# Transformer block: two attention kinds, layer norms and product-key experts

A Trainium2 kernel in Tile, and a series of changes to it. Each change is traced through the code, then its result is given.

After projections, two kinds of attention and a layer norm, the kernel routes each token to product-key experts. Token blocks 0 and 1 fetch their expert rows by `gather` on GpSimd into the "g" and "g2" rings, and `gather_use` consumes them on VectorE. Blocks 2 and 3 compute all 128 expert chunks: `h_part` and `gelu` give hidden values, `g_mm` builds gates from one-hots, and `y_mm` accumulates in PSUM. The first LEAD chunks run ahead, eight `h_part` parts each, before and between the `g_mm` steps, and their `us` tiles share the four "w" slots of `wst`. Under `with tc.manual_schedule():` each engine issues in code order; the Trainium skill's PSUM page states that the VectorE, ScalarE and GpSimd queues are strict FIFO and that matmuls start in program order, while tracked tile accesses order the engines against each other.

## The inputs

The reference program's inputs, by name, type and shape:

~~~text
x: float32 [1, 512, 1024]
w_in: float32 [1, 1024, 3072]
w_out: float32 [1, 1024, 1024]
ln1_g: float32 [1, 1024]
ln1_b: float32 [1, 1024]
peer_wq: float32 [1, 1024, 2048]
peer_sub_keys: float32 [1, 8, 2, 128, 128]
peer_u: float32 [1, 16384, 1024]
peer_v: float32 [1, 16384, 1024]
ln2_g: float32 [1, 1024]
ln2_b: float32 [1, 1024]
~~~

## The kernel

This version passes the check below.

~~~python
from contextlib import ExitStack
from itertools import cycle
import numpy as np
import concourse.bass as bass
import concourse.tile as tile
from concourse import mybir
from concourse._compat import with_exitstack
F32 = mybir.dt.float32
F32R = mybir.dt.float32r
BF16 = mybir.dt.bfloat16
I32 = mybir.dt.int32
U32 = mybir.dt.uint32
AF = mybir.ActivationFunctionType
OP = mybir.AluOpType
AX = mybir.AxisListType
PSUM = bass.MemoryType.PSUM
P = 128
S = 512
D = 1024
KD = D // P
NT = S // P
HD = 64
NH = 8
PH = 8
TOPK = 16
NSEL = PH * TOPK
ALPHA = float(np.float32(2.0 ** 0.25))
EPS = 1e-5
NEG = -1.0e30
FMIN = -3.0e38
CUTS = [16, 8, 5, 4, 3, 2, 2, 2] + [1] * 8
OFFS = [sum(CUTS[:i]) for i in range(16)]
NCAND = sum(CUTS)
def make_consts():
    half = 8
    inv_freq = (np.float32(500000.0) ** (-np.arange(half, dtype=np.float32) * np.float32(2.0) / np.float32(16))).astype(np.float32)
    ang = np.arange(S, dtype=np.float32)[:, None] * inv_freq[None, :]
    c, s_ = np.cos(ang), np.sin(ang)
    cs = np.concatenate([c, c, -s_, s_], axis=1).astype(np.float32)
    cs = np.ascontiguousarray(cs.reshape(NT, P, 32).transpose(1, 0, 2))
    t = np.arange(P)[:, None]
    s = np.arange(P)[None, :]
    blocks = []
    for delta in range(NT - 1, -1, -1):
        d = delta * P + t - s
        mult = ((d >= 0) & (d <= 128)).astype(np.float64) + ((d >= 0) & (d % 4 == 0)) + ((d >= 0) & (d % 16 == 0))
        with np.errstate(divide="ignore"):
            blocks.append(np.where(mult > 0, -np.log(mult), -NEG))
    mask_a = np.concatenate(blocks, axis=1).astype(np.float32)
    mask_b = np.where(t < s, 0.0, NEG).astype(np.float32)
    tri = np.where(t >= s, -1.0, 0.0).astype(np.float32)
    offs = np.array(OFFS, np.float32)
    doff = np.diff(np.array([0] + OFFS, np.float32))
    iota = np.arange(16, dtype=np.float32)
    small = np.concatenate([offs, doff, iota, np.arange(P, dtype=np.float32)])
    small = np.ascontiguousarray(np.broadcast_to(small[None, :], (P, 48 + P)).astype(np.float32))
    return {"c_cs": cs, "c_maska": mask_a, "c_maskb": mask_b, "c_tri": tri, "c_small": small,
            "c_ident": np.eye(P, dtype=np.float32)}
PARTS = (0,), (1, 2, 3)
SPAN = slice(0, P), slice(P, S)
ND = S - 2 * P
GRP = 16
NG32 = ND // GRP
CG = 8
TG = 4
LEAD = 32
KT = 6
MIXB = (2, 1, 2)
PRE0 = 40
HSTEP = 3
GSTEP = 24
GBUF = 3
GB1, GB2 = 5, 4
NG = 4 * P
GEND = P - 8
WBUF = 4
GST = 64
MAGIC = 12582912.0
PRE = 2 * P - 8
@with_exitstack
def build(ctx, nc, tc, a):
    def open_pool(stack, name, side, bufs=1, space=None):
        kw = {"space": space} if space is not None else {}
        return stack.enter_context(tc.tile_pool(name=name, bufs=bufs, side=side, **kw))
    const = open_pool(ctx, "const", "left")
    keep = open_pool(ctx, "keep", "left")
    ps_h = open_pool(ctx, "ps_h", "left", 2, PSUM)
    front = ctx.enter_context(ExitStack())
    ps_f = open_pool(front, "ps_f", "right", 1, PSUM)
    gat = open_pool(ctx, "gat", "right")
    rqs = ExitStack()
    rp = open_pool(rqs, "rp", "right")
    xsp = open_pool(rqs, "xsp", "right")
    wsp = open_pool(rqs, "wsp", "right")
    rq = open_pool(rqs, "rq", "right")
    wst = open_pool(ctx, "wst", "left", 2)
    qs = ExitStack()
    qkv = open_pool(qs, "qkv", "left")
    work = open_pool(qs, "work", "left", 2)
    qws = ExitStack()
    qw = open_pool(qws, "qw", "left")
    def high(pool, src, shape, nm, bufs=2):
        hi = pool.tile(shape, F32R, name=nm + "h", bufs=bufs)
        lo = pool.tile(shape, F32R, name=nm + "l", bufs=bufs)
        nc.scalar.activation(hi, src, AF.Copy)
        return hi, lo
    def low(src, parts):
        nc.vector.tensor_sub(parts[1], src, parts[0].bitcast(F32))
    def mm3(ps, ah, al, bh, bl, first, last, **kw):
        nc.tensor.matmul(ps, ah, bh, start=first, stop=False, **kw)
        nc.tensor.matmul(ps, ah, bl, start=False, stop=False, **kw)
        nc.tensor.matmul(ps, al, bh, start=False, stop=last, **kw)
    def wload(src, shape):
        w = wst.tile(shape, F32, name="w", bufs=WBUF)
        nc.sync.dma_start(w, src)
        parts = high(wsp, w, shape, "w")
        low(w, parts)
        return parts
    def bank(nm):
        return (ps_h if nm == "h" else ps_f).tile([P, 512], F32, name=nm, bufs={"h": 2, "mm": 3}.get(nm, 1))
    def half_stats(r, st, i):
        nc.vector.bn_stats(st[:, i], r[:, i * 512:(i + 1) * 512])
    def stats_tile():
        return keep.tile([P, 2, 6], F32, name="st", bufs=4)
    def stats(st):
        mv = keep.tile([P, 2], F32, name="mv", bufs=2)
        nc.vector.bn_aggr(mv, st.rearrange("p a b -> p (a b)"))
        w = keep.tile([P, 4], F32, name="lw", bufs=2)
        nc.vector.tensor_scalar_add(w[:, 0:1], mv[:, 1:2], EPS)
        nc.scalar.activation(w[:, 1:2], w[:, 0:1], AF.Ln)
        nc.scalar.activation(w[:, 2:3], w[:, 1:2], AF.Exp, scale=-0.5)
        nc.vector.tensor_mul(w[:, 3:4], w[:, 2:3], w[:, 2:3])
        nc.vector.tensor_mul(w[:, 3:4], w[:, 3:4], w[:, 0:1])
        nc.vector.tensor_scalar(w[:, 3:4], w[:, 3:4], -0.5, 1.5, op0=OP.mult, op1=OP.add)
        nc.vector.tensor_mul(w[:, 2:3], w[:, 2:3], w[:, 3:4])
        return mv, w[:, 2:3]
    def transpose4(src):
        tr = bank("tr").rearrange("p (j t) -> p j t", j=4)
        for j in range(4):
            nc.tensor.transpose(tr[:, j], src[:, j * P:(j + 1) * P], ident)
        return tr
    nc.scalar.preload_act_table_set("natural_log_exp_and_others")
    ones = const.tile([P, 1], F32, name="ones")
    nc.vector.memset(ones, 1.0)
    x2 = keep.tile([P, NT, D], F32, name="x2")
    gate0 = keep.tile([P, NSEL], F32, name="gate0")
    eidx = keep.tile([P, NSEL], I32, name="eidx")
    hg = keep.tile([P, NSEL], F32, name="hg")
    gate1 = keep.tile([P, NSEL], F32, name="gate1")
    eidx1 = keep.tile([P, NSEL], I32, name="eidx1")
    hg1 = keep.tile([P, NSEL], F32, name="hg1")
    gd = tc.dram_tile([P, P // CG, NG32 - 1, CG, GRP], F32, name="gd")
    xh = xsp.tile([P, KD, S], F32R, name="x2h")
    xl = xsp.tile([P, KD, S], F32R, name="x2l")
    x0f = xsp.tile([P, KD, P], F32, name="x0f")
    kA = qkv.tile([P, 4, S], F32, name="kA")
    kB = qkv.tile([P, 4, S], F32, name="kB")
    qA, qB = {}, {}
    v = qkv.tile([P, NT, D], F32, name="v")
    ident = const.tile([P, P], F32, name="c_ident")
    cs = const.tile([P, NT, 32], F32, name="c_cs")
    small = const.tile([P, 48 + P], F32, name="c_small")
    iota = small[:, 48:]
    def xs(tb, k):
        sl = slice(tb * P, (tb + 1) * P)
        return xh[:, k, sl], xl[:, k, sl]
    def xm(pair, k):
        return xh[:, k, SPAN[pair]], xl[:, k, SPAN[pair]]
    def um(ps, n):
        return ps.rearrange("p (b t) -> p b t", b=n)
    def load_x(pair, k):
        t = qw.tile([P, 3 * P], F32, name="xt", bufs=2)[:, :P * len(PARTS[pair])]
        nc.sync.dma_start(t, a["xT"][:, k, SPAN[pair]])
        return t
    def split_x(pair, k, t):
        h, l = xm(pair, k)
        nc.scalar.activation(h, t, AF.Copy)
        nc.vector.tensor_sub(l, t, h.bitcast(F32))
    def rotary(q, tb):
        c_ = cs[:, tb, None, :]
        t1 = qw.tile([P, NH, 16], F32, name="t1")
        t2 = qw.tile([P, NH, 16], F32, name="t2")
        nc.vector.tensor_mul(t1, q[:, :, 0:16], c_[:, :, 0:16].to_broadcast([P, NH, 16]))
        nc.vector.tensor_mul(t2[:, :, 0:8], q[:, :, 8:16], c_[:, :, 16:24].to_broadcast([P, NH, 8]))
        nc.vector.tensor_mul(t2[:, :, 8:16], q[:, :, 0:8], c_[:, :, 24:32].to_broadcast([P, NH, 8]))
        nc.vector.tensor_add(q[:, :, 0:16], t1, t2)
    def turn(q, dst):
        tr = bank("tr").rearrange("p (j t) -> p j t", j=4)
        for j in range(4):
            nc.tensor.transpose(tr[:, j], q[:, 2 * j:2 * j + 2].rearrange("p h d -> p (h d)"), ident)
        nc.scalar.activation(dst, tr, AF.Copy)
    def project_in(pair):
        tbs = PARTS[pair]
        n = len(tbs)
        for g, (kind, dst, scale) in enumerate((("rot", kA, 1.0), ("tok", 0, 1.0), ("rot", qA, -0.125), ("t", kB, 1.0),
                                                ("tok", 512, 1.0), ("t", qB, 0.125))):
            if isinstance(dst, dict):
                dst[pair] = qkv.tile([P, 4, n * P], F32, name=f"q{'AB'[dst is qB]}{pair}")
                dst = dst[pair]
            elif kind != "tok":
                dst = dst[:, :, SPAN[pair]]
            pst = None if kind == "t" and pair else [bank("mm") for _ in range(n)]
            wd, kn = (256, 4) if kind == "t" else (512, 2)
            for i in range(4):
                ch, kq = (i // 2, i % 2) if kind == "t" else (0, i)
                src = a["w_in"][g, i].rearrange("p (k c) -> p k c", k=kn)
                if g == 0:
                    w = wst.tile([P, 2, 512], F32, name="w", bufs=WBUF)
                    wh, wl = (wsp.tile([P, 2, 512], F32R, name=n_, bufs=2) for n_ in ("wh", "wl"))
                    xt = []
                    for k in range(2):
                        (nc.scalar if pair == 0 else nc.sync).dma_start(w[:, k], src[:, k])
                        xt.append(load_x(pair, 2 * kq + k))
                    for k in range(2):
                        nc.scalar.activation(wh[:, k], w[:, k], AF.Copy)
                        split_x(pair, 2 * kq + k, xt[k])
                        low(w[:, k], (wh[:, k], wl[:, k]))
                else:
                    wh, wl = wload(src, [P, kn, wd])
                if kind == "t" and pair and kq == 0:
                    pst = [bank("mm") for _ in range(2)]
                for k in range(kn):
                    kk = kn * kq + k
                    if kind == "t" and pair:
                        for j in range(2):
                            sl = slice(j * P, (j + 1) * P)
                            mm3(pst[j][:, :n * P], wh[:, k, sl], wl[:, k, sl], *xm(pair, kk), kk == 0, kk == KD - 1)
                    else:
                        for t in range(n):
                            mm3(pst[t][:, ch * wd:(ch + 1) * wd], *xs(tbs[t], kk), wh[:, k], wl[:, k], kk == 0, kk == KD - 1)
                if kind == "t" and pair and kq == 1:
                    for j in range(2):
                        nc.scalar.activation(dst[:, 2 * ch + j], pst[j][:, :n * P], AF.Copy, scale=scale)
                yield
            if pair == 0 and g == 0:
                for t, n_ in ((ident, "c_ident"), (cs, "c_cs"), (small, "c_small")):
                    nc.gpsimd.dma_start(t, a[n_])
            if kind == "tok":
                for t in range(n):
                    nc.scalar.activation(v[:, tbs[t], dst:dst + 512], pst[t], AF.Copy)
            elif kind == "rot" or pair == 0:
                for t in range(n):
                    q = qw.tile([P, NH, HD], F32, name="q", bufs=2)
                    nc.scalar.activation(q.rearrange("p h d -> p (h d)"), pst[t], AF.Copy, scale=scale)
                    if kind == "rot":
                        rotary(q, tbs[t])
                    turn(q, dst[:, :, t * P:(t + 1) * P])
    def heads_a(tb, done):
        n = (tb + 1) * P
        nm = work.tile([P, NH], F32, name="nm", bufs=3)
        z = work.tile([P, NH], F32, name="z", bufs=3)
        rz = work.tile([P, NH], F32, name="rz", bufs=3)
        po = bank("h")
        for h in range(NH):
            rows = slice((h % 2) * 64, (h % 2) * 64 + 64)
            ps = bank(next(tags))
            nc.tensor.matmul(ps[:, :n], qA[tb > 0][rows, h // 2, max(tb - 1, 0) * P:max(tb, 1) * P], kA[rows, h // 2, :n], start=True, stop=True)
            s_ = work.tile([P, 512], F32, name="su", bufs=4)
            nc.vector.tensor_tensor_reduce(s_[:, :n], ps[:, :n], maska[:, (3 - tb) * P:], 1.0, 3.0e38,
                                           op0=OP.add, op1=OP.min, accum_out=nm[:, h:h + 1])
            nc.scalar.activation(s_[:, :n], s_[:, :n], AF.Exp, bias=nm[:, h:h + 1], scale=-1.0, accum_out=z[:, h:h + 1])
            tr = ps.rearrange("p (b t) -> p b t", b=4)
            for kb in range(tb + 1):
                nc.tensor.transpose(tr[:, kb], s_[:, kb * P:(kb + 1) * P], ident)
            pT = s_.rearrange("p (b t) -> p b t", b=4)
            nc.scalar.activation(pT[:, :tb + 1], tr[:, :tb + 1], AF.Copy)
            for kb in range(tb + 1):
                nc.tensor.matmul(po[:, h * HD:(h + 1) * HD], pT[:, kb], v[:, kb, h * HD:(h + 1) * HD], start=kb == 0, stop=kb == tb)
            yield
        o = work.tile([P, 512], F32, name="o", bufs=3)
        nc.vector.reciprocal(rz, z)
        nc.vector.tensor_mul(o.rearrange("p (h d) -> p h d", h=NH), po.rearrange("p (h d) -> p h d", h=NH), rz[:, :, None].to_broadcast([P, NH, HD]))
        done.append((o, tb, 0))
    def heads_b(tb, done):
        n = (tb + 1) * P
        po = bank("h")
        for h in range(NH):
            rows = slice((h % 2) * 64, (h % 2) * 64 + 64)
            ps = bank(next(tags)).rearrange("p (b t) -> p b t", b=4)
            for kb in range(tb + 1):
                nc.tensor.matmul(ps[:, kb], kB[rows, h // 2, kb * P:(kb + 1) * P], qB[tb > 0][rows, h // 2, max(tb - 1, 0) * P:max(tb, 1) * P],
                                 start=kb == 0, stop=False, skip_group_check=True)
            nc.tensor.matmul(ps[:, tb], identb, maskb, start=False, stop=True, skip_group_check=True)
            zf = ps.rearrange("p b t -> p (b t)")[:, :n]
            u = work.tile([P, 512], F32, name="su", bufs=4)
            nc.scalar.activation(u[:, :n], zf, AF.Abs)
            nc.scalar.activation(u[:, :n], u[:, :n], AF.Exp, scale=-1.0)
            nc.scalar.activation(u[:, :n], u[:, :n], AF.Ln, bias=ones)
            nc.vector.scalar_tensor_tensor(u[:, :n], zf, 0.0, u[:, :n], op0=OP.max, op1=OP.add)
            nc.tensor.matmul(zf, tri, u[:, :n], start=False, stop=tb == 0, skip_group_check=True)
            for j in range(1, tb + 1):
                nc.tensor.matmul(zf[:, :n - j * P], mones, u[:, j * P:n], start=False, stop=j == tb, skip_group_check=True)
            at = u.rearrange("p (b t) -> p b t", b=4)
            nc.scalar.activation(u[:, :n], zf, AF.Exp)
            for kb in range(tb + 1):
                nc.tensor.matmul(po[:, h * HD:(h + 1) * HD], at[:, kb], v[:, kb, 512 + h * HD:512 + (h + 1) * HD], start=kb == 0, stop=kb == tb)
            yield
        o = work.tile([P, 512], F32, name="o", bufs=3)
        nc.scalar.activation(o, po, AF.Copy)
        done.append((o, tb, 4))
    def xcol(tb, ks):
        return x1[:, ks] if tb == 1 else xf[:, ks, (tb - 2) * P:(tb - 1) * P]
    def place(done):
        for o, tb, k0 in done:
            tr = transpose4(o)
            if tb:
                nc.scalar.activation(xcol(tb, slice(k0, k0 + 4)), tr, AF.Copy)
                continue
            nc.scalar.activation(x0(slice(k0, k0 + 4)), tr, AF.Copy)
        done.clear()
    def attend_a(tb):
        done = []
        yield from heads_a(tb, done)
        place(done)
    def attend_b(tb):
        done = []
        yield from heads_b(tb, done)
        place(done)
    def x0(ks):
        return x0f[:, ks]
    def until(main, side, ratio):
        n = 0
        for _ in main:
            n += 1
            while n >= ratio:
                n -= ratio
                next(side, None)
    def chain(*steps):
        for s_ in steps:
            yield from s_
    def run(*steps):
        ratio = steps[-1] if isinstance(steps[-1], tuple) else (1,) * len(steps)
        for _ in mix(*steps[:len(ratio)], ratio):
            pass
    def mix(*steps):
        ratio = steps[-1]
        live = [(s_, r) for s_, r in zip(steps, ratio)]
        while live:
            for s_, r in list(live):
                for _ in range(r):
                    if next(s_, s_) is s_:
                        live.remove((s_, r))
                        break
                    yield
    def head(steps, n):
        for _ in range(n):
            if next(steps, steps) is steps:
                return
            yield
    sts = {}
    top, topi = {}, {}
    def add_out(tb, c, ps):
        sl = slice(c * 512, (c + 1) * 512)
        nc.vector.scalar_tensor_tensor(x2[:, tb, sl], x2[:, tb, sl], ALPHA, ps, op0=OP.mult, op1=OP.add)
        if c == 0:
            sts[tb] = stats_tile()
        half_stats(x2[:, tb], sts[tb], c)
    def wraw(src, shape):
        w = wst.tile(shape, F32, name="w", bufs=WBUF)
        nc.sync.dma_start(w, src)
        return w
    def project_first():
        for c in range(2):
            ps = bank("h")
            for kq in range(4):
                w = wraw(a["w_out"][c, kq], [P, 2, 512])
                for k in range(2):
                    kk = 2 * kq + k
                    nc.tensor.matmul(ps, x0(kk), w[:, k], start=kk == 0, stop=kk == KD - 1)
                yield
            add_out(0, c, ps)
    wo, ln1 = {}, []
    def project_out(tb, tag):
        for c in range(2):
            ps = bank(tag)
            for kq in range(4):
                if tb == 1:
                    wo[c, kq] = wop.tile([P, 2, 512], F32, name=f"wo{c}{kq}")
                    nc.sync.dma_start(wo[c, kq], a["w_out"][c, kq])
                for k in range(2):
                    kk = 2 * kq + k
                    nc.tensor.matmul(ps, xcol(tb, kk), wo[c, kq][:, k], start=kk == 0, stop=kk == KD - 1)
                yield
            add_out(tb, c, ps)
    def normalize(tb):
        t = [] if tb == 0 else ln1
        if not t:
            for n in ("ln1_g", "ln1_b"):
                t.append(wst.tile([P, D], F32, name="w", bufs=WBUF) if tb == 0 else wop.tile([P, D], F32, name=n))
                nc.sync.dma_start(t[-1], a[n].to_broadcast([P, D]))
        r = x2[:, tb]
        mv, rs = stats(sts[tb])
        nc.vector.scalar_tensor_tensor(r, r, mv[:, 0:1], t[0], op0=OP.subtract, op1=OP.mult)
        nc.vector.scalar_tensor_tensor(r, r, rs, t[1], op0=OP.mult, op1=OP.add)
        yield
        for g in range(2):
            tr = transpose4(r[:, g * 512:(g + 1) * 512])
            ks = slice(4 * g, 4 * g + 4)
            if tb:
                nc.scalar.activation(xcol(tb, ks), tr, AF.Copy)
            else:
                nc.scalar.activation(x0(ks), tr, AF.Copy)
        yield
    def topk16(tb, i, sc):
        s2 = rq.tile([P, P], F32, name="s2", bufs=3)
        nc.vector.max(top[tb][:, i, 0:8], sc)
        nc.vector.max_index(topi[tb][:, i, 0:8], top[tb][:, i, 0:8], sc)
        nc.vector.match_replace(s2, top[tb][:, i, 0:8], sc, FMIN)
        nc.vector.max(top[tb][:, i, 8:16], s2)
        nc.vector.max_index(topi[tb][:, i, 8:16], top[tb][:, i, 8:16], s2)
    def keys(c):
        skT = wst.tile([P, 2, P], F32, name="skT", bufs=2)
        nc.sync.dma_start(skT, a["skT"][:, 2 * c:2 * c + 2])
        return skT
    def tops(tbs):
        for tb in tbs:
            p = r1 if tb == 1 else rp
            top[tb] = p.tile([P, 16, 16], F32, name=f"top{tb}")
            topi[tb] = p.tile([P, 16, 16], U32, name=f"topi{tb}")
    def query_first():
        tops((0,))
        ws = [wraw(a["peer_wq"][:, 0, kh], [P, 4, 256]) for kh in range(2)]
        for c in range(8):
            skT = keys(c)
            sc = rq.tile([P, 3, P], F32, name="sc", bufs=2)
            for j in range(2):
                sl = slice(j * P, (j + 1) * P)
                ps = bank("h")[:, :P]
                for kk in range(KD):
                    nc.tensor.matmul(ps, ws[kk // 4][:, kk % 4, sl], x0(kk), start=kk == 0, stop=kk == KD - 1)
                qT = rq.tile([P, 3 * P], F32, name="qT", bufs=2)[:, :P]
                nc.scalar.activation(qT, ps, AF.Copy)
                psc = bank("ab"[j])[:, :P]
                nc.tensor.matmul(psc, qT, skT[:, j], start=True, stop=True)
                nc.scalar.activation(sc[:, j], psc, AF.Copy)
            if c < 7:
                ws = [wraw(a["peer_wq"][:, c + 1, kh], [P, 4, 256]) for kh in range(2)]
            for j in range(2):
                topk16(0, 2 * c + j, sc[:, j])
            yield
    def query_rest():
        tbs = PARTS[1]
        n = len(tbs) * P
        tops(tbs)
        def raw(c):
            ws = []
            for kh in range(2):
                ws.append(wq.tile([P, 4, 256], F32, name="wq", bufs=4))
                nc.sync.dma_start(ws[-1], a["peer_wq"][:, c, kh])
            return ws
        ws = raw(0)
        for c in range(8):
            nxt = raw(c + 1) if c < 7 else None
            skT = keys(c)
            for j in range(2):
                sl = slice(j * P, (j + 1) * P)
                ps = bank("ab"[j])[:, :n]
                for kk in range(KD):
                    for cols, x_ in ((slice(0, P), x1), (slice(P, n), xf)):
                        nc.tensor.matmul(ps[:, cols], ws[kk // 4][:, kk % 4, sl], x_[:, kk], start=kk == 0 and x_ is x1, stop=kk == KD - 1, skip_group_check=True)
                qT = rq.tile([P, 3 * P], F32, name="qT", bufs=2)
                nc.scalar.activation(qT, ps, AF.Copy)
                psc = bank("mm")[:, :n]
                for t in range(len(tbs)):
                    sl = slice(t * P, (t + 1) * P)
                    nc.tensor.matmul(psc[:, sl], qT[:, sl], skT[:, j], start=True, stop=True)
                sc = rq.tile([P, 3, P], F32, name="sc", bufs=2)
                nc.scalar.activation(sc.rearrange("p t n -> p (t n)"), psc, AF.Copy)
                for t, tb in enumerate(tbs):
                    topk16(tb, 2 * c + j, sc[:, t])
                yield
            ws = nxt
    def route_steps(tb):
        tv = top[tb].rearrange("p (h c) k -> p h c k", c=2)
        topf = rq.tile([P, 8, 2, 16], F32, name="topf", bufs=1)
        nc.vector.tensor_copy(topf.rearrange("p h c k -> p (h c k)"), topi[tb].rearrange("p i k -> p (i k)"))
        topb = rq.tile([P, PH, 16], BF16, name="topb", bufs=1)
        nc.vector.tensor_copy(topb, topf[:, :, 1])
        cand = rq.tile([P, PH, NCAND], F32, name="cand", bufs=1)
        for i in range(8):
            c = CUTS[i]
            nc.vector.tensor_add(cand[:, :, OFFS[i]:OFFS[i] + c], tv[:, :, 1, 0:c], tv[:, :, 0, i:i + 1].to_broadcast([P, PH, c]))
        nc.vector.tensor_add(cand[:, :, OFFS[8]:NCAND], tv[:, :, 0, 8:16], tv[:, :, 1, 0:1].to_broadcast([P, PH, 8]))
        yield
        best = rq.tile([P, PH, 16], F32, name="best", bufs=1)
        posu = rq.tile([P, PH, 16], U32, name="posu", bufs=1)
        for h in range(PH):
            c2 = rq.tile([P, NCAND], F32, name="c2", bufs=2)
            nc.vector.max(best[:, h, 0:8], cand[:, h])
            nc.vector.max_index(posu[:, h, 0:8], best[:, h, 0:8], cand[:, h])
            nc.vector.match_replace(c2, best[:, h, 0:8], cand[:, h], FMIN)
            nc.vector.max(best[:, h, 8:16], c2)
            nc.vector.max_index(posu[:, h, 8:16], best[:, h, 8:16], c2)
            yield
        gt_ = (gate0, gate1)[tb].rearrange("p (h k) -> p h k", h=PH) if tb < 2 else rq.tile([P, PH, 16], F32, name="gate", bufs=1)
        nc.vector.tensor_sub(gt_, best, best[:, :, 0:1].to_broadcast([P, PH, 16]))
        nc.scalar.activation(gt_, gt_, AF.Exp)
        pos = rq.tile([P, NSEL], F32, name="pos", bufs=1)
        nc.vector.tensor_copy(pos, posu.rearrange("p h k -> p (h k)"))
        t64 = rq.tile([P, PH, 16], F32, name="t64", bufs=1)
        nc.vector.tensor_scalar_mul(t64, topf[:, :, 0], 64.0)
        d0 = rq.tile([P, PH, 16], F32, name="d0", bufs=1)
        nc.vector.tensor_copy(d0[:, :, 0:1], t64[:, :, 0:1])
        nc.vector.tensor_sub(d0[:, :, 1:16], t64[:, :, 1:16], t64[:, :, 0:15])
        nc.vector.tensor_add(d0, d0, small[:, None, 16:32].to_broadcast([P, PH, 16]))
        H2, HS = PH // 2, NSEL // 2
        yield
        big = [P, H2, 16, 16]
        i1 = rq.tile([P, NSEL], F32, name="i1", bufs=1)
        i2 = rq.tile([P, NSEL], F32, name="i2", bufs=1)
        bo = rq.tile([P, NSEL], F32, name="bo", bufs=1)
        for e in range(2):
            sl = slice(e * HS, (e + 1) * HS)
            ge = wst.tile([P, HS, 16], F32, name="w", bufs=WBUF)
            gev = ge.rearrange("p (h k) j -> p h k j", h=H2)
            nc.vector.tensor_tensor(ge, pos[:, sl, None].to_broadcast([P, HS, 16]), small[:, None, 0:16].to_broadcast([P, HS, 16]), op=OP.is_ge)
            yield
            nc.vector.tensor_mul(gev, gev, d0[:, e * H2:(e + 1) * H2, None, :].to_broadcast(big))
            yield
            nc.vector.reduce_sum(bo[:, sl], ge, axis=AX.X)
            yield
        gz = rq.tile([P, PH], F32, name="gz", bufs=1)
        nc.vector.reduce_sum(gz, gt_, axis=AX.X)
        nc.vector.reciprocal(gz, gz)
        nc.vector.tensor_mul(gt_, gt_, gz[:, :, None].to_broadcast([P, PH, 16]))
        nc.vector.tensor_sub(bo, bo, pos)
        nc.vector.tensor_scalar(i1, bo, 1.0 / 64.0, MAGIC, op0=OP.mult, op1=OP.add)
        nc.vector.tensor_scalar(i1, i1, MAGIC, None, op0=OP.subtract)
        nc.vector.scalar_tensor_tensor(bo, i1, 64.0, bo, op0=OP.mult, op1=OP.subtract)
        for e in range(2):
            sl = slice(e * HS, (e + 1) * HS)
            eq = rq.tile([P, HS, 16], BF16, name="eq", bufs=1)
            nc.vector.tensor_tensor(eq, bo[:, sl, None].to_broadcast([P, HS, 16]), small[:, None, 32:48].to_broadcast([P, HS, 16]), op=OP.is_equal)
            yield
            eqv = eq.rearrange("p (h k) j -> p h k j", h=H2)
            nc.vector.tensor_mul(eqv, eqv, topb[:, e * H2:(e + 1) * H2, None, :].to_broadcast(big))
            yield
            for w_ in (8, 4, 2):
                nc.vector.tensor_add(eq[:, :, :w_], eq[:, :, :w_], eq[:, :, w_:2 * w_])
            nc.vector.tensor_add(i2[:, sl], eq[:, :, 0], eq[:, :, 1])
            yield
        if tb < 2:
            nc.vector.scalar_tensor_tensor((eidx, eidx1)[tb], i1, float(P), i2, op0=OP.mult, op1=OP.add)
            return
        tr = bank("tr").rearrange("p (j t) -> p j t", j=4)
        for j, s_ in enumerate((i1, i2, gt_.rearrange("p h k -> p (h k)"))):
            nc.tensor.transpose(tr[:, j], s_, ident)
        s1 = rp.tile([P, P], BF16, name="s1", bufs=2)
        sg = rp.tile([P, 2, P], F32, name="sg", bufs=2)
        nc.scalar.activation(s1, tr[:, 0], AF.Copy)
        nc.scalar.activation(sg, tr[:, 1:3], AF.Copy)
        gate[tb] = s1, sg
        yield
    def load_x2():
        for tb in range(NT):
            for _ in range(4):
                yield
            nc.sync.dma_start(x2[:, tb], a["x"][tb * P:(tb + 1) * P])
    gus = {}
    yg = []
    g2 = []
    sets = (eidx, gate0, hg), (eidx1, gate1, hg1)
    def gather(n):
        tb, kind, j = n // (2 * P), n // P % 2, n % P
        u = gat.tile([P, D], F32, name="g", bufs=GB1) if not g2 or n % (GB1 + GB2) < GB1 else g2[0].tile([P, D], F32, name="g2", bufs=GB2)
        nc.gpsimd.indirect_dma_start(out=u, out_offset=None, in_=a["peer_v" if kind else "peer_u"],
                                     in_offset=bass.IndirectOffsetOnAxis(ap=sets[tb][0][:, j:j + 1], axis=0))
        return u
    def gather_use(n, u):
        tb, kind, j = n // (2 * P), n // P % 2, n % P
        _, gate_, hs = sets[tb]
        x = x2[:, tb]
        if kind == 0:
            nc.vector.scalar_tensor_tensor(u, u, 1.0, x, op0=OP.mult, op1=OP.mult, accum_out=hs[:, j:j + 1])
            if j == P - 1:
                nc.scalar.activation(hs, hs, AF.Gelu)
                nc.vector.tensor_mul(hs, hs, gate_)
                nc.vector.tensor_scalar_mul(x, x, ALPHA)
        elif j == 1:
            nc.vector.tensor_scalar_mul(yg[0], u, hs[:, j:j + 1])
        else:
            acc = (x, yg[0])[j % 2]
            nc.vector.scalar_tensor_tensor(acc, u, hs[:, j:j + 1], acc, op0=OP.mult, op1=OP.add)
        if kind and j == P - 1:
            nc.vector.tensor_add(x, x, yg[0])
    done = issued = 0
    limit = 0
    def gathers(n):
        nonlocal done, issued
        while done < n:
            ahead_ = GB1 + GB2 if g2 else GB1
            while issued < min(done + ahead_ - 1, limit):
                gus[issued] = gather(issued)
                issued += 1
            gather_use(done, gus.pop(done))
            done += 1
            yield
    run(project_in(0), load_x2())
    def wcl(name, shape):
        t = work.tile(shape, F32, name=name, bufs=1)
        nc.gpsimd.dma_start(t, a[name])
        return t
    maska = wcl("c_maska", [P, NT * P])
    tri = wcl("c_tri", [P, P])
    maskbf = work.tile([P, 512], F32, name="su", bufs=4)[:, :P]
    nc.gpsimd.dma_start(maskbf, a["c_maskb"])
    identb = work.tile([P, P], BF16, name="identb", bufs=1)
    nc.vector.tensor_copy(identb, ident)
    maskb = work.tile([P, P], BF16, name="maskb", bufs=1)
    nc.vector.tensor_copy(maskb, maskbf)
    mones = work.tile([P, P], F32, name="mones", bufs=1)
    nc.vector.memset(mones, -1.0)
    us, usp, gls, vs, vsp, acts, gts, gate = {}, {}, {}, {}, {}, {}, {}, {}
    steps = [(tb, t) for tb in (2, 3) for t in range(0, P, TG)]
    NS = len(steps)
    hot1, hot, hot2, gps, stages = {}, {}, {}, {}, {}
    def one_hot_b(s):
        if s < NS:
            tb, t = steps[s]
            hot1[s] = gb.tile([P, P, TG], BF16, name="o1b", bufs=GBUF)
            nc.vector.tensor_tensor(hot1[s], gate[tb][0][:, None, t:t + TG].to_broadcast([P, P, TG]), iob, op=OP.is_equal)
    def one_hot_2(s):
        if s < NS:
            tb, t = steps[s]
            hot2[s] = gb.tile([P, TG, P], F32, name="o2")
            nc.vector.tensor_tensor(hot2[s], gate[tb][1][:, 0, t:t + TG, None].to_broadcast([P, TG, P]),
                                    iota[:, None, :].to_broadcast([P, TG, P]), op=OP.is_equal)
    def gated(s):
        if s < NS:
            tb, t = steps[s]
            o1b = hot1.pop(s)
            hot[s] = gb.tile([P, TG, P], F32, name="o1", bufs=GBUF)
            for j in range(TG):
                nc.scalar.activation(hot[s][:, j], o1b[:, :, j], AF.Copy, scale=gate[tb][1][:, 1, t + j:t + j + 1])
    def g_mm(s):
        o1, o2 = hot.pop(s), hot2.pop(s)
        gps[s] = bank(("a", "b", "mm", "mm", "mm")[s % 5])
        for j in range(TG):
            nc.tensor.matmul(gps[s][:, j * P:(j + 1) * P], o2[:, j], o1[:, j], start=True, stop=True)
    def g_out(s):
        gi, t0 = s * TG // GRP, s * TG % GRP
        if t0 == 0:
            stages[0] = gb.tile([P, P, GRP], F32, name="stage") if gi < NG32 - 1 else glast
        nc.scalar.activation(stages[0][:, :, t0:t0 + TG], gps.pop(s).rearrange("p (j i) -> p i j", j=TG), AF.Copy)
        if t0 + TG == GRP and gi < NG32 - 1:
            for i in range(0, P, GST):
                nc.sync.dma_start(gd[:, i // CG:(i + GST) // CG, gi], stages[0][:, i:i + GST].rearrange("p (g c) t -> p g c t", c=CG))
    def load_u(c):
        if c < P:
            us[c] = wst.tile([P, KD, P], F32, name="w", bufs=WBUF)
            nc.sync.dma_start(us[c], a["uT"][c])
    def gelu(c, ps):
        if c % 2 == 0:
            gls[c // 2] = up.tile([P, 2, ND], F32, name="gl", bufs=LEAD // 2 + 2)
        nc.scalar.activation(gls[c // 2][:, c % 2], ps[:, :ND], AF.Gelu)
    hps = {}
    def h_part(c, k0, k1):
        if k0 == 0:
            hps[c] = ps_h.tile([P, 512], F32, name="h", bufs=2)
        for k in range(k0, k1):
            nc.tensor.matmul(hps[c][:, :ND], us[c][:, k], xf[:, k], start=k == 0, stop=k == KD - 1)
        if k1 == KD:
            del us[c]
    def h_mm(c):
        if c < P:
            h_part(c, 0, KD)
            gelu(c, hps.pop(c))
    ahead = iter([(c, k) for c in range(LEAD) for k in range(KD)])
    def run_ahead(n):
        out = None
        for _ in range(n):
            nxt_ = next(ahead, None)
            if nxt_ is None:
                break
            c, k = nxt_
            if c == k == 0:
                for i in range(3):
                    load_u(i)
            if k == 0:
                load_u(c + 3)
                if c and c - 1 in hps:
                    out = c - 1
            h_part(c, k, k + 1)
        if out is not None:
            gelu(out, hps.pop(out))
    def whole_ahead():
        for _ in range(2):
            run_ahead(KD)
            yield
    tags = cycle("ab")
    proj = project_in(1)
    run(attend_a(0))
    until(attend_b(0), proj, 4)
    run(project_first())
    until(normalize(0), proj, 1)
    until(query_first(), proj, 8)
    until(route_steps(0), proj, 3)
    rest = []
    limit = PRE0
    run(gathers(PRE0), proj, chain(*(heads_a(tb, rest) for tb in (1, 2, 3))), MIXB)
    qws.close()
    rqs.close()
    xf = open_pool(ctx, "xfp", "right").tile([P, KD, 2 * P], F32, name="xf")
    g2.append(open_pool(ctx, "g2", "right"))
    yg.append(g2[0].tile([P, D], F32, name="yg"))
    r1 = open_pool(ctx, "r1", "right")
    rp = open_pool(rqs, "rp", "right")
    wqs = ExitStack()
    x1 = open_pool(wqs, "x1p", "right").tile([P, KD, P], F32, name="x1")
    wos = ExitStack()
    wop = open_pool(wos, "wop", "right")
    limit = 2 * P
    gs = gathers(2 * P)
    place(rest)
    tags = cycle(("a", "b", "mm", "mm"))
    run(attend_b(1), head(gs, 24), (1, 3))
    run(attend_b(2), chain(project_out(1, "mm"), normalize(1)), head(gs, 28), (1, 1, 3))
    run(attend_b(3), chain(project_out(2, "mm"), normalize(2)), head(gs, 28), (1, 1, 3))
    run(project_out(3, "mm"), head(gs, 16), (1, 2))
    run(normalize(3))
    qs.close()
    wos.close()
    up = open_pool(ctx, "up", "left")
    rq = open_pool(wqs, "rq", "right")
    wq = open_pool(wqs, "wq", "right")
    until(query_rest(), mix(whole_ahead(), head(gs, 40), (1, 8)), 0.5)
    wqs.close()
    glast = open_pool(ctx, "gls", "left").tile([P, P, GRP], F32, name="glast")
    gtp = open_pool(ctx, "gtp", "left", 2)
    rq = open_pool(rqs, "rq", "right")
    gb = open_pool(rqs, "gb", "right", 2)
    iob = gb.tile([P, P, TG], BF16, name="iob", bufs=1)
    nc.vector.tensor_copy(iob, iota[:, :, None].to_broadcast([P, P, TG]))
    def load_g(c):
        if c < P and c % CG == 0:
            gts[c // CG] = gtp.tile([P, NG32 - 1, CG, GRP], F32, name="gt")
            nc.sync.dma_start(gts[c // CG], gd[:, c // CG])
    def load_v(c):
        if c >= P:
            return
        vs[c] = vp.tile([P, D], F32, name="v", bufs=4)
        nc.sync.dma_start(vs[c], a["peer_v"][c * P:(c + 1) * P])
    with tc.manual_schedule():
        for i, _ in enumerate(route_steps(2)):
            if i % 3 == 0:
                run_ahead(KD)
        one_hot_b(0)
        one_hot_b(1)
        gated(0)
        one_hot_2(0)
        third = route_steps(3)
        for s in range(NS):
            one_hot_b(s + 2)
            gated(s + 1)
            one_hot_2(s + 1)
            if next(third, third) is third or s > NS - GSTEP:
                for _ in head(gs, 1):
                    pass
            g_mm(s)
            if s:
                g_out(s - 1)
            run_ahead(HSTEP - (s % 4 == 3))
        g_out(NS - 1)
        rqs.close()
        vp = open_pool(ctx, "vp", "left", 2)
        rq = open_pool(ctx, "rq", "right")
        for n in range(4):
            load_v(n)
        load_g(0)
        def split_v(c, part=3):
            if c < P:
                if part & 1:
                    k = c % 3 if c >= P - 9 else 0
                    if k:
                        pool, nm, n = ((gat, "g", GB1), (g2[0], "g2", GB2))[k - 1]
                        vsp[c] = [pool.tile([P, D], F32R, name=nm, bufs=n) for _ in range(2)]
                    else:
                        vsp[c] = [vp.tile([P, D], F32R, name="v" + s_, bufs=3) for s_ in "hl"]
                    nc.scalar.activation(vsp[c][0], vs[c], AF.Copy)
                if part & 2:
                    low(vs.pop(c), vsp[c])
        for c, k in ahead:
            if k == 0:
                load_u(c + 3)
            h_part(c, k, KD)
            if c - 1 in hps:
                gelu(c - 1, hps.pop(c - 1))
            for _ in range(KD - 1 - k):
                next(ahead)
            for _ in head(gs, 3):
                pass
        gelu(LEAD - 1, hps.pop(LEAD - 1))
        split_v(0)
        front.close()
        ps_y = open_pool(ctx, "ps_y", "right", 1, PSUM)
        yps = [[ps_y.tile([P, 512], F32, name=f"y{t}{h}") for h in range(2)] for t in range(2)]
        def act_prep(c, n, part=3):
            if part & 1:
                gl = gls[c // 2][:, c % 2:c % 2 + n]
                g4 = gl.rearrange("p n (a b) -> p n a b", b=GRP)
                nc.vector.tensor_mul(g4[:, :, :-1], g4[:, :, :-1], gts[c // CG][:, :, c % CG:c % CG + n].rearrange("p a n b -> p n a b"))
                nc.vector.tensor_mul(gl[:, :, ND - GRP:], gl[:, :, ND - GRP:], glast[:, c:c + n])
                if n == 1:
                    hl = up.tile([P, 1, 2 * ND], F32R, name="gl", bufs=LEAD // 2 + 2)
                else:
                    hl = vp.tile([P, 2, 2 * ND], F32R, name="a", bufs=2)
                nc.scalar.activation(hl[:, :, :ND], gl, AF.Copy)
                for i in range(n):
                    acts[c + i] = hl[:, i]
                pre_a[c] = hl, gl
            if part & 2:
                hl, gl = pre_a.pop(c)
                nc.vector.tensor_sub(hl[:, :, ND:], gl, hl[:, :, :ND].bitcast(F32))
        def y_mm(t, c, halves=(0, 1)):
            ah, al = (acts[c][:, b_ + t * P:b_ + (t + 1) * P] for b_ in (0, ND))
            vh, vl = vsp[c]
            terms = (ah, vh), (ah, vl), (al, vh)
            for n, (s_, w_) in enumerate(terms):
                for hf in halves:
                    nc.tensor.matmul(yps[t][hf], s_, w_[:, hf * 512:(hf + 1) * 512],
                                     start=c == 0 and n == 0, stop=c == P - 1 and n == len(terms) - 1)
        def final(tb):
            sls = [slice(hf * 512, (hf + 1) * 512) for hf in range(2)]
            st = stats_tile()
            if tb < 2:
                y = x2[:, tb]
                for hf in range(2):
                    half_stats(y, st, hf)
                yield
            else:
                y = wst.tile([P, D], F32, name="w", bufs=WBUF)
                for hf, sl in enumerate(sls):
                    nc.vector.scalar_tensor_tensor(y[:, sl], x2[:, tb, sl], ALPHA, yps[tb - 2][hf], op0=OP.mult, op1=OP.add)
                    half_stats(y, st, hf)
                    yield
            mv, rs = stats(st)
            yield
            for sl in sls:
                nc.vector.scalar_tensor_tensor(y[:, sl], y[:, sl], mv[:, 0:1], ln2[0][:, sl], op0=OP.subtract, op1=OP.mult)
                nc.vector.scalar_tensor_tensor(y[:, sl], y[:, sl], rs, ln2[1][:, sl], op0=OP.mult, op1=OP.add)
                (nc.gpsimd if tb < 2 else nc.sync).dma_start(a["out"][tb * P:(tb + 1) * P, sl], y[:, sl])
                yield
        pre_a = {}
        act_prep(0, 2)
        late = route_steps(1)
        todo2 = iter(())
        def spent(b, e):
            return 0.16 * (e - b) + 0.84 * max(0, min(e, P - LEAD) - b)
        pre = done
        nxt = {"v": 1, "a": 2, "l": 4}
        def upto(kind, last, use):
            now = list(range(nxt[kind], min(last, P - 1) + 1))
            nxt[kind] += len(now)
            for c in now:
                use(c)
            return now
        def upto_a(last):
            now = []
            while nxt["a"] <= min(last, P - 1):
                c = nxt["a"]
                n = 2 if c < P - 12 else 1
                nxt["a"] += n
                act_prep(c, n, 1)
                now.append((c, n))
            return now
        def split_all(c):
            ext = max(0, c - (P - 11))
            nv = upto("v", min(c + 5, c + 1 + (c > P - LEAD) + ext), lambda k: split_v(k, 1))
            na = upto_a(c + 1 + max(0, ext - 1))
            for k in nv:
                split_v(k, 2)
            for k in na:
                act_prep(*k, 2)
        for c in range(P - KT):
            split_all(c)
            goal = min(NG, pre - (-(NG - pre) * spent(0, c) // spent(0, GEND)))
            if limit < NG:
                next(late, None)
                if next(late, late) is late:
                    limit = NG
            goal = min(goal, limit)
            if done < goal:
                for _ in gathers(int(goal)):
                    pass
                if done == NG:
                    todo2 = chain(todo2, final(1))
            next(todo2, None)
            h_mm(c + LEAD)
            for t in range(2):
                y_mm(t, c)
            load_u(c + LEAD + 3)
            load_g(c + 4)
            upto("l", nxt["v"] + 2, load_v)
            if c == P - LEAD:
                nc.scalar.preload_act_table_set("natural_log_exp_and_others")
                todo2 = final(0)
                ln2 = []
                for n in ("ln2_g", "ln2_b"):
                    ln2.append(wst.tile([P, D], F32, name="w", bufs=WBUF))
                    nc.sync.dma_start(ln2[-1], a[n].to_broadcast([P, D]))
        upto("l", P, load_v)
        for c in range(P - KT, P):
            split_all(c)
        run(todo2)
        for t in range(2):
            for hfs in ((0, 1),) if t == 0 else ((0,), (1,)):
                for c in range(P - KT, P):
                    y_mm(t, c, hfs)
            run(final(t + 2))
def by_tile(w, g):
    if g in (3, 4):
        return w.reshape(2, 4, P, 2, 256).transpose(3, 0, 2, 1, 4).reshape(4, P, 1024)
    return w.reshape(4, 2, P, 512).transpose(0, 2, 1, 3).reshape(4, P, 1024)
def layout(inputs):
    f = {k: np.asarray(v) for k, v in inputs.items()}
    x = f["x"].reshape(S, D)
    arr = {
        "x": x,
        "xT": x.T.reshape(KD, P, S).transpose(1, 0, 2),
        "w_in": np.stack([by_tile(f["w_in"].reshape(D, 6, 512)[:, g], g) for g in (1, 2, 0, 4, 5, 3)]),
        "w_out": f["w_out"].reshape(4, 2, P, 2, 512).transpose(3, 0, 2, 1, 4),
        "peer_wq": f["peer_wq"].reshape(2, 4, P, 8, 256).transpose(2, 3, 0, 1, 4),
        "skT": f["peer_sub_keys"].reshape(16, P, P).transpose(2, 0, 1),
        "peer_u": f["peer_u"].reshape(P * P, D),
        "peer_v": f["peer_v"].reshape(P * P, D),
        "uT": f["peer_u"].reshape(P, P, KD, P).transpose(0, 3, 2, 1),
    }
    for n in ("ln1_g", "ln1_b", "ln2_g", "ln2_b"):
        arr[n] = f[n].reshape(1, D)
    arr.update(make_consts())
    return {k: np.ascontiguousarray(v) for k, v in arr.items()}
def kernel(**inputs):
    import concourse.bacc as bacc
    from concourse.bass_utils import run_bass_kernel_spmd
    nc = bacc.Bacc("TRN2", target_bir_lowering=False, num_devices=1)
    arrays = layout(inputs)
    aps = {n: nc.dram_tensor(n, v.shape, mybir.dt.from_np(v.dtype), kind="ExternalInput").ap() for n, v in arrays.items()}
    aps["out"] = nc.dram_tensor("out", (S, D), F32, kind="ExternalOutput").ap()
    with tile.TileContext(nc) as tc:
        build(nc, tc, aps)
    r = run_bass_kernel_spmd(nc, [arrays], core_ids=[0])
    return r.results[0]["out"].reshape(1, S, D)
~~~

## The check

Each version is built for the chip and then run in the instruction-level simulator with its race detector on. The run must end, and the outputs must be finite and agree with the reference within bounds. A version can fail by a data race (a PSUM bank conflict among them), a semaphore race, a deadlock, NaN or inf, wrong values, a read of memory that it has not written, or a refusal by the build. The simulator fills memory that was never written with NaN and refuses most reads of bytes that still belong to an earlier tile. Tile gives a tile its slot at its first write; tiles of one tag take their slots in the order in which the code first writes them, while other ready work may be reordered; a deadlock over slots is found when the kernel is built.

## Change 1, to the kernel above

~~~diff
--- before.py
+++ after.py
@@ -63,7 +63,7 @@
 NG32 = ND // GRP
 CG = 8
 TG = 4
-LEAD = 32
+LEAD = 34
 KT = 6
 MIXB = (2, 1, 2)
 PRE0 = 40
@@ -640,7 +640,7 @@
     def g_out(s):
         gi, t0 = s * TG // GRP, s * TG % GRP
         if t0 == 0:
-            stages[0] = gb.tile([P, P, GRP], F32, name="stage") if gi < NG32 - 1 else glast
+            stages[0] = stg.tile([P, P, GRP], F32, name="stage") if gi < NG32 - 1 else glast
         nc.scalar.activation(stages[0][:, :, t0:t0 + TG], gps.pop(s).rearrange("p (j i) -> p i j", j=TG), AF.Copy)
         if t0 + TG == GRP and gi < NG32 - 1:
             for i in range(0, P, GST):
@@ -723,10 +723,11 @@
     up = open_pool(ctx, "up", "left")
     rq = open_pool(wqs, "rq", "right")
     wq = open_pool(wqs, "wq", "right")
-    until(query_rest(), mix(whole_ahead(), head(gs, 40), (1, 8)), 0.5)
+    until(query_rest(), mix(whole_ahead(), head(gs, 46), (1, 10)), 0.4)
     wqs.close()
     glast = open_pool(ctx, "gls", "left").tile([P, P, GRP], F32, name="glast")
     gtp = open_pool(ctx, "gtp", "left", 2)
+    stg = open_pool(rqs, "stg", "right", 2)
     rq = open_pool(rqs, "rq", "right")
     gb = open_pool(rqs, "gb", "right", 2)
     iob = gb.tile([P, P, TG], BF16, name="iob", bufs=1)
@@ -759,14 +760,15 @@
             g_mm(s)
             if s:
                 g_out(s - 1)
-            run_ahead(HSTEP - (s % 4 == 3))
+            run_ahead(HSTEP + (s % 4 == 0))
         g_out(NS - 1)
         rqs.close()
         vp = open_pool(ctx, "vp", "left", 2)
         rq = open_pool(ctx, "rq", "right")
-        for n in range(4):
+        load_v(0)
+        load_g(0)
+        for n in range(1, 4):
             load_v(n)
-        load_g(0)
         def split_v(c, part=3):
             if c < P:
                 if part & 1:
@@ -790,6 +792,9 @@
             for _ in head(gs, 3):
                 pass
         gelu(LEAD - 1, hps.pop(LEAD - 1))
+        late = route_steps(1)
+        for _ in head(late, 15):
+            pass
         split_v(0)
         front.close()
         ps_y = open_pool(ctx, "ps_y", "right", 1, PSUM)
@@ -800,19 +805,20 @@
                 g4 = gl.rearrange("p n (a b) -> p n a b", b=GRP)
                 nc.vector.tensor_mul(g4[:, :, :-1], g4[:, :, :-1], gts[c // CG][:, :, c % CG:c % CG + n].rearrange("p a n b -> p n a b"))
                 nc.vector.tensor_mul(gl[:, :, ND - GRP:], gl[:, :, ND - GRP:], glast[:, c:c + n])
-                if n == 1:
-                    hl = up.tile([P, 1, 2 * ND], F32R, name="gl", bufs=LEAD // 2 + 2)
+                if c >= P - 12:
+                    ah, al = (up.tile([P, 2, ND], F32R, name="gl", bufs=LEAD // 2 + 2) for _ in range(2))
                 else:
                     hl = vp.tile([P, 2, 2 * ND], F32R, name="a", bufs=2)
-                nc.scalar.activation(hl[:, :, :ND], gl, AF.Copy)
+                    ah, al = hl[:, :, :ND], hl[:, :, ND:]
+                nc.scalar.activation(ah, gl, AF.Copy)
                 for i in range(n):
-                    acts[c + i] = hl[:, i]
-                pre_a[c] = hl, gl
+                    acts[c + i] = ah[:, i], al[:, i]
+                pre_a[c] = ah, al, gl
             if part & 2:
-                hl, gl = pre_a.pop(c)
-                nc.vector.tensor_sub(hl[:, :, ND:], gl, hl[:, :, :ND].bitcast(F32))
+                ah, al, gl = pre_a.pop(c)
+                nc.vector.tensor_sub(al, gl, ah.bitcast(F32))
         def y_mm(t, c, halves=(0, 1)):
-            ah, al = (acts[c][:, b_ + t * P:b_ + (t + 1) * P] for b_ in (0, ND))
+            ah, al = (x_[:, t * P:(t + 1) * P] for x_ in acts[c])
             vh, vl = vsp[c]
             terms = (ah, vh), (ah, vl), (al, vh)
             for n, (s_, w_) in enumerate(terms):
@@ -842,7 +848,6 @@
                 yield
         pre_a = {}
         act_prep(0, 2)
-        late = route_steps(1)
         todo2 = iter(())
         def spent(b, e):
             return 0.16 * (e - b) + 0.84 * max(0, min(e, P - LEAD) - b)
@@ -858,7 +863,7 @@
             now = []
             while nxt["a"] <= min(last, P - 1):
                 c = nxt["a"]
-                n = 2 if c < P - 12 else 1
+                n = 2
                 nxt["a"] += n
                 act_prep(c, n, 1)
                 now.append((c, n))
~~~

This raises LEAD to 34, takes 13 run_ahead parts per four steps, moves stage to stg, pairs the last acts and starts route_steps(1) earlier. Two things are to be checked: whether each ge of route_steps(3) gets a "w" slot without waiting on h_part reads that themselves wait behind it, and whether the "gl" ring holds the paired ah and al beside the gls still unread.

`next(third, third)` is called once per step, and its eleventh call, in step 10, writes the first `ge`. Ten chunks are complete before the loop. Steps 0 to 9 take 4, 3, 3, 3, 4, 3, 3, 3, 4 and 3 parts, 33 in all: chunks 10 to 13 and part 0 of chunk 14. That part's `load_u(c + 3)` filled us[17], so us[14] to us[17] hold all four "w" slots. us[14] needs seven more parts: three come in step 10, three in step 11, the last in step 12.

In step 12 that part stands on TensorE behind g_mm(12), which reads hot2[12]. `one_hot_2(s + 1)` writes hot2[12] on VectorE in step 11, behind ge. So ge waits for us[14], us[14] for g_mm(12), g_mm(12) for one_hot_2(12), and that for ge. Every later `gather_use` queues behind ge too, so the "g" ring stops.

The "gl" ring has 19 slots against twelve ah and al tiles and one unread gls, and takes no part.

Verdict: it deadlocks.

Result: the version deadlocked.

~~~text
DeadlockException: Deadlock detected!
Tile g_5621 (needed by I-5624, InstDMACopy from kernel.py::566) is waiting for a slot of tag 'g' (without tag= or offset=, a tile's tag is its name) of pool 'gat' (bufs=5); all of that tag's slots are held by g_4590, g_4595, g_4645, g_5568, g_5591.
Tile w_5261 (needed by I-5262, InstTensorTensor from kernel.py::516) is waiting for a slot of tag 'w' (without tag= or offset=, a tile's tag is its name) of pool 'wst' (bufs=4); all of that tag's slots are held by w_5048, w_5105, w_5181, w_5244.
If the tiles on a line above must be live at the same time, raise bufs= for their tag or give some of them another tag.
  line 944, in kernel: with tile.TileContext(nc) as tc:
~~~

## Change 2, to the kernel above

~~~diff
--- before.py
+++ after.py
@@ -713,9 +713,9 @@
     gs = gathers(2 * P)
     place(rest)
     tags = cycle(("a", "b", "mm", "mm"))
-    run(attend_b(1), head(gs, 24), (1, 3))
-    run(attend_b(2), chain(project_out(1, "mm"), normalize(1)), head(gs, 28), (1, 1, 3))
-    run(attend_b(3), chain(project_out(2, "mm"), normalize(2)), head(gs, 28), (1, 1, 3))
+    run(attend_b(1), head(gs, 28), (1, 4))
+    run(attend_b(2), chain(project_out(1, "mm"), normalize(1)), head(gs, 32), (1, 1, 4))
+    run(attend_b(3), chain(project_out(2, "mm"), normalize(2)), head(gs, 32), (1, 1, 4))
     run(project_out(3, "mm"), head(gs, 16), (1, 2))
     run(normalize(3))
     qs.close()
~~~

This consumes more of the tb 0 gathers during attend_b(1), attend_b(2) and attend_b(3), at four per step instead of three. Two things are to be checked: whether every column of hg is written before the Gelu and the ALPHA scaling of x2 that now fall inside attend_b(3), and whether each gather reuses a "g" or "g2" slot only after its gather_use.

PRE0 leaves `done` at 40, and the three mixes raise it to 68, 100 and 132. Index n below 128 has kind 0 and writes column n of hg through accum_out. `done` rises by one per gather_use, so n = 127, the 28th gather beside attend_b(3), follows columns 0 to 126, and its own column write precedes `nc.scalar.activation(hs, hs, AF.Gelu)`. Gelu reads the whole tile and is made to wait for all 128 writes. The ALPHA scaling follows 128 reads of x2[:, 0]; project_out(2) and normalize(2) touch only x2[:, 2], attend_b(3) touches none, and gate0 is finished by route_steps(0). Both operations see complete data.

`issued < min(done + ahead_ - 1, limit)` with ahead_ = 9 lets at most eight consecutive gathers be open. `n % (GB1 + GB2) < GB1` gives "g" five of nine residues and "g2" four. Gather n therefore takes the slot of n - 9, and `done` is then at least n - 7, so that tile's gather_use already stands ahead. The first 40 are all consumed before g2 opens. No slot is reused early.

Verdict: it passes the check.

Result: the version passed the check.

## Change 3, to the kernel above

~~~diff
--- before.py
+++ after.py
@@ -63,7 +63,7 @@
 NG32 = ND // GRP
 CG = 8
 TG = 4
-LEAD = 32
+LEAD = 28
 KT = 6
 MIXB = (2, 1, 2)
 PRE0 = 40
@@ -511,7 +511,7 @@
         bo = rq.tile([P, NSEL], F32, name="bo", bufs=1)
         for e in range(2):
             sl = slice(e * HS, (e + 1) * HS)
-            ge = wst.tile([P, HS, 16], F32, name="w", bufs=WBUF)
+            ge = (rq if tb else wst).tile([P, HS, 16], F32, name="w", bufs=1 if tb else WBUF)
             gev = ge.rearrange("p (h k) j -> p h k j", h=H2)
             nc.vector.tensor_tensor(ge, pos[:, sl, None].to_broadcast([P, HS, 16]), small[:, None, 0:16].to_broadcast([P, HS, 16]), op=OP.is_ge)
             yield
@@ -640,7 +640,7 @@
     def g_out(s):
         gi, t0 = s * TG // GRP, s * TG % GRP
         if t0 == 0:
-            stages[0] = gb.tile([P, P, GRP], F32, name="stage") if gi < NG32 - 1 else glast
+            stages[0] = stg.tile([P, P, GRP], F32, name="stage") if gi < NG32 - 1 else glast
         nc.scalar.activation(stages[0][:, :, t0:t0 + TG], gps.pop(s).rearrange("p (j i) -> p i j", j=TG), AF.Copy)
         if t0 + TG == GRP and gi < NG32 - 1:
             for i in range(0, P, GST):
@@ -723,10 +723,11 @@
     up = open_pool(ctx, "up", "left")
     rq = open_pool(wqs, "rq", "right")
     wq = open_pool(wqs, "wq", "right")
-    until(query_rest(), mix(whole_ahead(), head(gs, 40), (1, 8)), 0.5)
+    until(query_rest(), mix(whole_ahead(), head(gs, 46), (1, 10)), 0.4)
     wqs.close()
     glast = open_pool(ctx, "gls", "left").tile([P, P, GRP], F32, name="glast")
     gtp = open_pool(ctx, "gtp", "left", 2)
+    stg = open_pool(rqs, "stg", "right", 2)
     rq = open_pool(rqs, "rq", "right")
     gb = open_pool(rqs, "gb", "right", 2)
     iob = gb.tile([P, P, TG], BF16, name="iob", bufs=1)
@@ -759,14 +760,15 @@
             g_mm(s)
             if s:
                 g_out(s - 1)
-            run_ahead(HSTEP - (s % 4 == 3))
+            run_ahead(HSTEP - (s % 2))
         g_out(NS - 1)
         rqs.close()
         vp = open_pool(ctx, "vp", "left", 2)
         rq = open_pool(ctx, "rq", "right")
-        for n in range(4):
+        load_v(0)
+        load_g(0)
+        for n in range(1, 4):
             load_v(n)
-        load_g(0)
         def split_v(c, part=3):
             if c < P:
                 if part & 1:
@@ -790,6 +792,9 @@
             for _ in head(gs, 3):
                 pass
         gelu(LEAD - 1, hps.pop(LEAD - 1))
+        late = route_steps(1)
+        for _ in head(late, 15):
+            pass
         split_v(0)
         front.close()
         ps_y = open_pool(ctx, "ps_y", "right", 1, PSUM)
@@ -800,19 +805,20 @@
                 g4 = gl.rearrange("p n (a b) -> p n a b", b=GRP)
                 nc.vector.tensor_mul(g4[:, :, :-1], g4[:, :, :-1], gts[c // CG][:, :, c % CG:c % CG + n].rearrange("p a n b -> p n a b"))
                 nc.vector.tensor_mul(gl[:, :, ND - GRP:], gl[:, :, ND - GRP:], glast[:, c:c + n])
-                if n == 1:
-                    hl = up.tile([P, 1, 2 * ND], F32R, name="gl", bufs=LEAD // 2 + 2)
+                if c >= P - 12:
+                    ah, al = (up.tile([P, 2, ND], F32R, name="gl", bufs=LEAD // 2 + 2) for _ in range(2))
                 else:
                     hl = vp.tile([P, 2, 2 * ND], F32R, name="a", bufs=2)
-                nc.scalar.activation(hl[:, :, :ND], gl, AF.Copy)
+                    ah, al = hl[:, :, :ND], hl[:, :, ND:]
+                nc.scalar.activation(ah, gl, AF.Copy)
                 for i in range(n):
-                    acts[c + i] = hl[:, i]
-                pre_a[c] = hl, gl
+                    acts[c + i] = ah[:, i], al[:, i]
+                pre_a[c] = ah, al, gl
             if part & 2:
-                hl, gl = pre_a.pop(c)
-                nc.vector.tensor_sub(hl[:, :, ND:], gl, hl[:, :, :ND].bitcast(F32))
+                ah, al, gl = pre_a.pop(c)
+                nc.vector.tensor_sub(al, gl, ah.bitcast(F32))
         def y_mm(t, c, halves=(0, 1)):
-            ah, al = (acts[c][:, b_ + t * P:b_ + (t + 1) * P] for b_ in (0, ND))
+            ah, al = (x_[:, t * P:(t + 1) * P] for x_ in acts[c])
             vh, vl = vsp[c]
             terms = (ah, vh), (ah, vl), (al, vh)
             for n, (s_, w_) in enumerate(terms):
@@ -842,7 +848,6 @@
                 yield
         pre_a = {}
         act_prep(0, 2)
-        late = route_steps(1)
         todo2 = iter(())
         def spent(b, e):
             return 0.16 * (e - b) + 0.84 * max(0, min(e, P - LEAD) - b)
@@ -858,7 +863,7 @@
             now = []
             while nxt["a"] <= min(last, P - 1):
                 c = nxt["a"]
-                n = 2 if c < P - 12 else 1
+                n = 2
                 nxt["a"] += n
                 act_prep(c, n, 1)
                 now.append((c, n))
~~~

This lowers LEAD to 28, places ge in rq for tb above 0, slows run_ahead, moves stage to stg, pairs the last acts and starts route_steps(1) earlier. Two things are to be checked: whether rq with its added "w" buffer fits in SBUF beside stg, gb and up, and whether 16 "gl" buffers serve the paired ah and al beside the unread gls.

Per partition, const and keep take 21.1 KiB, wst 18, sixteen "gl" tiles of 2 KiB 32, gls 8, gtp 15, gat 20, xfp 8, g2 20 and r1 2: about 144. In the step loop rp adds 6.5, stg 16, gb 14 and rq 13.8 with its 4 KiB "w" buffer, about 194. After `rqs.close()` vp adds 48 and the new rq 13.3, about 205. The Trainium skill's SBUF page gives about 208 KiB usable, so both fit. One "w" buffer serves, since each ge's reduce_sum precedes the next ge on VectorE.

When gelu opens a tile at an even c, chunks c + 2 to c + 29 are unread, 14 tiles of 16. The pair 116 is prepared at c = 115 with six gls unread. Each pair takes two tiles, and its `tensor_sub` is the last read of one gls. Pair i, counted from 0, thus makes 2i + 2 halves beside 6 - i gls, at most 13 tiles. The ring serves them without any release by y_mm. The single `late` generator writes eidx1 before `limit = NG`.

Verdict: it passes the check.

Result: the version passed the check.

## Change 4, on top of change 3

~~~diff
--- before.py
+++ after.py
@@ -63,7 +63,7 @@
 NG32 = ND // GRP
 CG = 8
 TG = 4
-LEAD = 28
+LEAD = 30
 KT = 6
 MIXB = (2, 1, 2)
 PRE0 = 40
@@ -760,7 +760,7 @@
             g_mm(s)
             if s:
                 g_out(s - 1)
-            run_ahead(HSTEP - (s % 2))
+            run_ahead(HSTEP + (s % 4 == 0))
         g_out(NS - 1)
         rqs.close()
         vp = open_pool(ctx, "vp", "left", 2)
~~~

This raises LEAD from 28 to 30 and has run_ahead take 13 parts per four g_mm steps instead of ten. Two things are to be checked: whether the 17 "gl" buffers of up fit in SBUF together with stg, gb and the "w" buffer of rq, and whether each load_u(c + 3) waits only on h_part reads that can finish before it.

Seventeen "gl" tiles take 34 KiB per partition. With const and keep 21.1, wst 18, gls 8, gtp 15, gat 20, xfp 8, g2 20 and r1 2 the sum is 146.1. The step loop adds rp 6.5, stg 16, gb 14 and rq 13.8: 196.4. After `rqs.close()` vp adds 48 and the last rq, which has no "gate" tile, 13.3: 207.4. The Trainium skill's SBUF page leaves about 208, so the pools fit at both points.

ge for tb 3 lies in rq, so only us tiles use the "w" ring of wst in the loop. `load_u(c + 3)` is issued at part 0 of chunk c and takes the slot of us[c - 1], whose eighth part stands earlier on TensorE. That part waits for no g_mm beyond its own step s, and g_mm(s) needs only one-hots and gates of earlier steps. VectorE does not wait for this ring in the loop, so no circle forms.

Twelve rounds of 13 parts and four in step 48 make 160, and 80 + 160 = 30 × 8. us[30] to us[32] and hps[29] remain for the code after the loop.

Verdict: it passes the check.

Result: the version passed the check.

## Change 5, on top of change 4

~~~diff
--- before.py
+++ after.py
@@ -511,7 +511,7 @@
         bo = rq.tile([P, NSEL], F32, name="bo", bufs=1)
         for e in range(2):
             sl = slice(e * HS, (e + 1) * HS)
-            ge = (rq if tb else wst).tile([P, HS, 16], F32, name="w", bufs=1 if tb else WBUF)
+            ge = wst.tile([P, HS, 16], F32, name="w", bufs=WBUF)
             gev = ge.rearrange("p (h k) j -> p h k j", h=H2)
             nc.vector.tensor_tensor(ge, pos[:, sl, None].to_broadcast([P, HS, 16]), small[:, None, 0:16].to_broadcast([P, HS, 16]), op=OP.is_ge)
             yield
@@ -760,7 +760,7 @@
             g_mm(s)
             if s:
                 g_out(s - 1)
-            run_ahead(HSTEP + (s % 4 == 0))
+            run_ahead(HSTEP - (s % 2))
         g_out(NS - 1)
         rqs.close()
         vp = open_pool(ctx, "vp", "left", 2)
~~~

This returns ge to the "w" ring of wst for every tb and has run_ahead alternate three and two parts per g_mm step. Two things are to be checked: whether every chunk below LEAD passes through h_part and gelu exactly once, and whether the us tile whose slot ge takes is released by h_part calls that need no VectorE work queued behind ge.

Ten chunks, 80 parts, are complete before the loop. Its 64 steps of three and two parts add 160, and 240 is 30 × 8, so `ahead` ends with step 63. `run_ahead` meets each (c, k) once and calls gelu for c - 1 at the end of the call that takes part 0 of c; `gelu(LEAD - 1, hps.pop(LEAD - 1))` takes chunk 29. Every chunk is counted once.

The eleventh `next(third, third)`, in step 10, writes the first `ge`. Steps 0 to 9 have taken 25 parts: chunks 10 to 12 and part 0 of chunk 13, whose `load_u(c + 3)` filled us[16]. us[13] to us[16] hold all four "w" slots, and us[13] has seven parts to go. Step 10 takes three and step 11 two; the last two stand in step 12, on TensorE behind g_mm(12).

g_mm(12) reads hot2[12], which `one_hot_2(s + 1)` writes on VectorE in step 11, behind ge. So ge waits for us[13], us[13] for g_mm(12), g_mm(12) for VectorE, and VectorE stands at ge. The later `gather_use` calls queue there too, so the "g" ring stops.

Verdict: it deadlocks.

Result: the version deadlocked.

~~~text
DeadlockException: Deadlock detected!
Tile g_5589 (needed by I-5592, InstDMACopy from kernel.py::566) is waiting for a slot of tag 'g' (without tag= or offset=, a tile's tag is its name) of pool 'gat' (bufs=5); all of that tag's slots are held by g_4590, g_4595, g_4645, g_5542, g_5564.
Tile w_5249 (needed by I-5250, InstTensorTensor from kernel.py::516) is waiting for a slot of tag 'w' (without tag= or offset=, a tile's tag is its name) of pool 'wst' (bufs=4); all of that tag's slots are held by w_4991, w_5069, w_5148, w_5231.
If the tiles on a line above must be live at the same time, raise bufs= for their tag or give some of them another tag.
  line 944, in kernel: with tile.TileContext(nc) as tc:
~~~

## Change 6, to the kernel above

~~~diff
--- before.py
+++ after.py
@@ -764,9 +764,10 @@
         rqs.close()
         vp = open_pool(ctx, "vp", "left", 2)
         rq = open_pool(ctx, "rq", "right")
-        for n in range(4):
+        load_v(0)
+        load_g(0)
+        for n in range(1, 4):
             load_v(n)
-        load_g(0)
         def split_v(c, part=3):
             if c < P:
                 if part & 1:
@@ -790,6 +791,9 @@
             for _ in head(gs, 3):
                 pass
         gelu(LEAD - 1, hps.pop(LEAD - 1))
+        late = route_steps(1)
+        for _ in head(late, 15):
+            pass
         split_v(0)
         front.close()
         ps_y = open_pool(ctx, "ps_y", "right", 1, PSUM)
~~~

This issues load_g(0) after the first load_v and runs 15 steps of a route_steps(1) generator before split_v(0), while the later late = route_steps(1) stays. Two things are to be checked: whether the second generator rebuilds gate1 and eidx1 correctly over the rq tiles the first one wrote, and whether the additional ge tiles get "w" slots while us[LEAD] onward are unread.

Stopped at its 15th yield, the first generator has written topf, topb, cand, best, posu, pos, t64, d0, an unnormalised gate1 and half of bo; i1, i2 and eidx1 are unwritten. It reads top[1] and topi[1] and does not write them. The second generator starts from the same inputs, its `nc.vector.tensor_sub(gt_, best, ...)` overwrites all of gate1, and each rq slot it takes had its accessors earlier in the code. It ends at c = 11, where `limit = NG` first admits tb 1 gathers. gate1 and eidx1 come from one full pass.

The loop's 16 × 11 parts bring 80 to 256, 32 whole chunks, so us[32] to us[34] hold three "w" slots. The first ge takes that of us[31], whose last reads stand on TensorE behind g_mm(63), which needs no VectorE work behind ge. The second follows the first's reduce_sum, and its multiply is its last access.

The later generator's first ge, at c = 5, finds us[36] read by h_mm in c = 4. At c = 6 h_mm(37) and the first ge's reduce_sum have released two slots, for us[40] and the second ge. No wait points backwards.

Verdict: it passes the check.

Result: the version passed the check.
